# A change to a kernel

A Trainium2 kernel in raw Bass. Each change is traced through the code before it is run; then its result is given, and at the end why.

## The inputs

From the reference program:

~~~python
D_MODEL = 2048
BATCH = 1
SEQ = 256
DEPTH = 1
N_HEADS = 8
HEAD_DIM = 128
ATTN_W = N_HEADS * HEAD_DIM
MOBA_BLOCK = 256
MOBA_TOPK = 3
MOBA_QCHUNK = 64
N_BUCKETS = 32
MAX_DISTANCE = 128
LRU_W = D_MODEL // 2
LRU_BLOCKS = 8
LRU_BW = LRU_W // LRU_BLOCKS
LRU_CONV = 4
LRU_C = 8.0
SC_W = D_MODEL // 2
SC_CONV = 3
D_FF = 4 * D_MODEL
N_BRANCH = 3
EPS = 1e-6
IN_SPLITS = (ATTN_W, ATTN_W, ATTN_W, LRU_W, LRU_W, SC_W, SC_W, SC_W, N_BRANCH * D_MODEL)
N_IN = sum(IN_SPLITS)
SSD_WIDTH = D_MODEL // 2
SSD_HEAD_DIM = 64
SSD_HEADS = SSD_WIDTH // SSD_HEAD_DIM
SSD_GROUPS = 2
SSD_STATE = 128
SSD_CONV = 4
SSD_CHUNK = 128
ATT_WIDTH = D_MODEL - SSD_WIDTH
ATT_HEAD_DIM = 128
ATT_HEADS = ATT_WIDTH // ATT_HEAD_DIM
ATT_KV_HEADS = 4
IDX_HEADS = 16
IDX_HEAD_DIM = 64
IDX_TOPK_MAX = 256
Q_BLOCK = 128
D_FF_2 = 4 * D_MODEL
MIX_WIDTH = SSD_WIDTH + ATT_WIDTH
DT_COL_SCALE = 0.1
N_Z = SSD_WIDTH
N_BC = SSD_GROUPS * SSD_STATE
CONV_CH = SSD_WIDTH + 2 * N_BC
N_DT = SSD_HEADS
def setup_inputs(seed=0):
    out = dict(first_inputs(seed))
    for name, value in second_inputs(seed + 1).items():
        if name != "x":
            out[name + "_2"] = value
    return out
def setup_inputs(seed=0):
    import zlib
    import numpy as np
    out = dict(_drawn_inputs(seed))
    spreads = {}
    factors = {'gate_b': 6.342,
     'rel_table': 3.851,
     'lru_ba': 8.0,
     'lru_bx': 8.0,
     'conv_b_2': 6.881,
     'g_ssd_2': 4.582,
     'g_q_2': 8.0,
     'g_k_2': 8.0,
     'g_kidx_2': 5.306,
     'g_mlp_2': 3.439}
    for name, (base, spread) in spreads.items():
        noise = np.random.default_rng([zlib.crc32(name.encode()), seed]).standard_normal(out[name].shape)
        drawn = base * np.exp(spread * noise) if base else spread * noise
        out[name] = __import__('jax').numpy.asarray(drawn.astype(out[name].dtype))
    for name, factor in factors.items():
        out[name] = (out[name] * factor).astype(out[name].dtype)
    return out
~~~

## The kernel

This version passes the check below. Parts that the changes do not touch are left out, as marked.

~~~python
from contextlib import ExitStack
import numpy as np
import concourse.bass as bass
from concourse import mybir
F32 = mybir.dt.float32
F32R = mybir.dt.float32r
I32 = mybir.dt.int32
ALU = mybir.AluOpType
ACT = mybir.ActivationFunctionType
AX_X = mybir.AxisListType.X
ds = bass.ds
P = 128
T = 256
D = 2048
DT = D // P
KC = 8
CW = KC * P
NSLOT = 4
# ... lines 19 to 32 left out
MLP_CHUNKS = FF_GROUPS * 64
# ... lines 34 to 41 left out
CHUNKS = B_MLP2 + MLP_CHUNKS
# ... lines 43 to 46 left out
COLS = 512
# ... lines 48 to 69 left out
BLOCK_GROUPS = [(0, 0), (0, 1), (0, 2), (1, 0), (1, 1), (1, 2), (1, 3)]
SECOND_GROUPS = BLOCK_GROUPS[:-1]
N_BLOCK = 4
# ... lines 73 to 79 stand in the diff
BLOCK_COUNT = 0
for _l, _g in BLOCK_GROUPS:
    for _q in range(2 if (_l, _g) in SECOND_GROUPS else 1):
        BLOCK_PHASES.append((_l, _g, _q))
        for _j in BLOCK_STEPS[_q]:
            for _e in range(2):
                BLOCK_CHUNKS[(B_MLP2 if _l else B_MLP1) + 64 * _g + 32 + 16 * _q + 2 * BLOCK_ORDER[_q].index(_j) + _e] = (BLOCK_COUNT, _e)
            BLOCK_COUNT += 1
BLOCK_CHUNKS_AFTER = [sum(len(BLOCK_STEPS[q]) for _, _, q in BLOCK_PHASES[:r + 1]) for r in range(len(BLOCK_PHASES))]
class At:
    def __init__(self, base, *terms):
        self.base, self.terms = base, terms
    def plus(self, k):
        return At(self.base + k, *self.terms)
    def times(self, k):
        return At(self.base * k, *[(i, s * k) for i, s in self.terms])
    def value(self, k=0):
        v = self.base + k
        for i, step in self.terms:
            v = i * step + v
        return v
    def mod(self, n):
        assert all(s % n == 0 for _, s in self.terms)
        return self.base % n
    def div(self, n):
        assert all(s % n == 0 for _, s in self.terms)
        return At(self.base // n, *[(i, s // n) for i, s in self.terms])
    def least(self):
        return self.base
class Steps:
# ... lines 110 to 115 left out
    def wait(self, k=None, eng=None):
        (eng or self.eng).wait_ge(self.sem, self.rnd.times(self.per).value(self.k if k is None else k))
class Semaphores:
    def __init__(self, make):
# ... lines 120 to 124 left out
        self.hi_done = make("hi_done")
        self.lo_done = make("lo_done")
# ... lines 127 to 133 left out
        self.t_half = make("t_half")
        self.t_evac = make("t_evac")
# ... lines 136 to 139 left out
        self.rb_ready = make("rb_ready")
# ... lines 141 to 222 left out
        self.sums_step = make("sums_step")
        self.sums_made = make("sums_made")
        self.sums_hi = make("sums_hi")
        self.sums_lo = make("sums_lo")
        self.mixed_step = make("mixed_step")
# ... lines 228 to 234 stand in the diff
        self.m_added = make("m_added")
class HeadTiles:
    def __init__(self, take, k):
# ... lines 238 to 240 left out
def program(nc, x, x_rows, stream, gates, gateb, finalb, params, consts, onehot, table, bias_scratch, out):
    with ExitStack() as ctx:
# ... lines 243 to 254 left out
        raw_f = sb("raw", 3 * COLS + NSLOT * CW)[0]
        sums, raw = raw_f[:, 0:3 * COLS], raw_f[:, 3 * COLS:].rearrange("p (s c) -> p s c", s=NSLOT)
        whi = sb("whi", NSLOT * CW, F32R)[0].rearrange("p (s c) -> p s c", s=NSLOT)
        wlo = sb("wlo", NSLOT * CW, F32R)[0].rearrange("p (s c) -> p s c", s=NSLOT)
        X = sb("X", 2 * D)[0].rearrange("p (h c) -> p h c", h=2)
        a_w = sb("a_w", DT * 2 * T, F32R)[0].rearrange("p (m w) -> p m w", w=2 * T)
        a_hi, a_lo = a_w[:, :, 0:T], a_w[:, :, T:2 * T]
        b_f, at_b = sb("b_w", DT * 2 * T, F32R)
        b_w = b_f.rearrange("p (m w) -> p m w", w=2 * T)
# ... lines 264 to 301 left out
        rT, r1T, r2T, rrT, rsq = tsm[:, 26:28], tsm[:, 28:30], tsm[:, 30:32], tsm[:, 32:34], tsm[:, 34:36]
# ... lines 303 to 391 left out
        def tbanks(i, down=False):
            return (pS, pT) if i.mod(2) else (pO, pG) if down else (acc[0], acc[1])
        s = Semaphores(lambda name: ctx.enter_context(nc.semaphore(name)))
        x_landed = [ctx.enter_context(nc.semaphore(f"x_landed{k}")) for k in range(8)]
        landed = [ctx.enter_context(nc.semaphore(f"landed{k}")) for k in range(NSLOT)]
# ... lines 397 to 406 left out
        def phase(layer, g, q):
            return BLOCK_PHASES.index((layer, g, q)) if (layer, g, q) in BLOCK_PHASES else None
# ... lines 409 to 423 left out
        def _(sp):
            def load(c, slot):
                sp.dma_start(raw[:, slot, :], stream[ds(c, 1)].rearrange("a p c -> (a p) c")).then_inc(landed[slot], 16)
            sp.dma_start(par, params).then_inc(s.par_landed, 16)
            load(0, 0)
            for c in range(1, NSLOT):
                for k in (2 * c, 2 * c + 1):
                    sp.dma_start(xF[:, 2 * k:2 * k + 2, :], x[:, 2 * k:2 * k + 2, :]).then_inc(x_landed[k], 16)
                load(c, c)
# ... lines 433 to 444 stand in the diff
        def _(pool):
            for k in range(2):
                nc.gpsimd.memset(l1[k].xr[:, 0:3], 0.0)
                nc.gpsimd.memset(l1[k].cx[:, 0:2], 0.0)
            nc.gpsimd.memset(L, 0.0).then_inc(s.pads, 1)
            for n in range(NG):
                pool.wait_ge(s.lo_done, 5 + 2 * n)
                pool.dma_start(X[:, :, COLS * n:COLS * n + COLS], x_rows[:, :, COLS * n:COLS * n + COLS])\
# ... lines 453 to 467 left out
            for q in range(4):
                for n, g in enumerate(GATE_ORDER):
                    if q or n == 2:
                        pool.wait_ge(s.t_evac, 2 * G_Y + 12 * q + (-2, -8, 2)[n])
# ... lines 472 to 477 left out
            def add_columns(i, n):
                for h in range(2):
                    pool.wait_ge(s.t_evac, 2 * (i + n) + h + 1)
# ... lines 481 to 511 left out
        def _(act):
            A = nc.scalar.activation
            def prep(c):
# ... lines 515 to 517 left out
                slot = c.mod(NSLOT)
                act.wait_ge(landed[slot], c.div(NSLOT).times(16).value(16))
                if c.least() >= NSLOT:
                    act.wait_ge(s.mm_done, c.value(1 - NSLOT))
                k, second = (None, 0) if c.terms else BLOCK_CHUNKS.get(c.base, (None, 0))
                if second:
                    act.wait_ge(s.sums_made, k + 1)
                A(whi[:, slot, :], raw[:, slot, :], ACT.Copy).then_inc(s.hi_done, 1)
# ... lines 526 to 531 left out
            def square_x(i, n, base, part=0, ready=None):
                for h in range(2):
# ... lines 534 to 536 left out
                    if i is not None:
                        act.wait_ge(s.t_evac if ready is None else ready, (2 * i if ready is None else 2 * n) + h + 1)
# ... lines 539 to 619 left out
            def values(g):
                for h, ps in enumerate(tbanks(At(g))):
                    if h == 0:
                        act.wait_ge(s.t_half, g + 1)
                    else:
                        act.wait_ge(s.mm_done, 8 * g + 8)
                    act.wait_ge(s.rb_ready, 1)
                    A(l1_v[:, h, COLS * g:COLS * g + COLS], ps, ACT.Copy, scale=rT[:, h:h + 1]).then_inc(s.t_evac, 1)
# ... lines 628 to 657 left out
            def mix(q, first):
                c, i = q.times(36).plus(B_Y), q.times(6).plus(G_Y)
                def gates(c, i, slot, side=None, turn=False):
                    for j in range(8):
                        prep(c.plus(j))
                        if side is not None and j % 2 == 0:
                            side1(side + j // 2, At(7))
                        if turn and j == 2:
                            mix_hi(q.plus(-1))
                    for h in range(2):
                        act.wait_ge(s.t_evac, i.times(2).value(h + 1))
                        A(gate[slot][h], gate[slot][h], ACT.Tanh, scale=0.5).then_inc(s.gate_th, 1)
                def outs(c):
                    for j in range(4):
                        prep(c.plus(j))
                gates(c, i, 0, 0 if first else None, not first)
                gates(c.plus(8), i.plus(1), 1, 4 if first else None)
                outs(c.plus(16))
                outs(c.plus(20))
# ... lines 677 to 684 stand in the diff
                        square_x(G_OUT1 + n - 1, n - 1, 8)
                    prep(At(B_OUT1 + 8 * n + j))
                    if j == 2:
# ... lines 688 to 698 left out
            def drain_parts(layer, g, q):
                r = phase(layer, g, q)
                act.wait_ge(s.block_done, BLOCK_CHUNKS_AFTER[r])
                if layer and not g:
                    act.wait_ge(s.m_added, 8)
                if r and not g:
                    act.wait_ge(s.m_free, 4 * r)
                for n in range(4):
                    A(parts[q][n], (acc[0], acc[1], pV, pN)[n], ACT.Copy).then_inc(s.m_free, 1)
            def mlp(b, a, i0, layer, stage, gain, before):
                for g in range(FF_GROUPS):
                    p = block_group(layer, g)
                    def up(m):
                        n = m.plus(64 * layer + 16 * g)
                        c, e = m.times(2).plus(b + 64 * g), m.plus(a + 16 * g)
                        first = g == 0 and m.base == 0 and not m.terms
                        if first:
                            square_x(before, NG - 1, 8 + 24 * layer)
                            norm_hi(stage, NG - 1, gain)
                        prep(c)
                        act.wait_ge(s.mm_done, c.value(2))
                        if n.least() > 0:
                            act.wait_ge(s.up_dve, n.times(2).value())
                        apart(act)
                        A(t1, acc[e.mod(2)][:, T:2 * T], ACT.Copy).then_inc(s.up_copied, 1)
                        prep(c.plus(1))
                        act.wait_ge(s.up_dve, n.times(2).value(2))
                        apart(act)
                        part = block_tile(p, m)
                        A(tile(b_hi, m), even if part == 0 else t2, ACT.Copy).then_inc(s.hid_hi, 1)
                        if part == 1:
                            act.wait_ge(s.mixed_made, N_BLOCK * p + m.base // 2 + 1)
                            A(mixed_hi[:, m.base // 2, :], mixed, ACT.Copy).then_inc(s.mixed_hi, 1)
                    def down_pair(q):
                        c, i = b + 64 * g + 32 + 16 * q, i0 + 4 * g + 2 * q
# ... lines 734 to 759 stand in the diff
                        for j in range(8):
                            if last and layer == 0 and n and j in (0, 1):
                                square_x(i - 1, n - 1, 16, j, s.x2_done if j else None)
# ... lines 763 to 765 left out
                        if last and layer == 1 and n >= LATE_OUT:
                            if n == LATE_OUT and p is not None:
                                act.wait_ge(s.m_added, 16)
                            for r in range(n if n > LATE_OUT else 0, n + 1):
                                for h in range(2):
                                    act.wait_ge(s.t_evac, 2 * (i - n + r) + h + 1)
                                    act.dma_start(out[:, h, COLS * r:COLS * r + COLS], X[:, h, COLS * r:COLS * r + COLS])\
                                        .then_inc(s.out_landed, 16)
# ... lines 774 to 782 stand in the diff
                    if (layer, g) in SECOND_GROUPS:
                        down_pair(0)
                        down_pair(1)
# ... lines 786 to 793 left out
            def unit_half(u):
                unit_done(unit_end(u))
                if u == 0:
                    act.wait_ge(s.t_evac, 2 * G_K + 2)
# ... lines 798 to 857 left out
            act.wait_ge(s.t_half, G_K + 1)
# ... lines 859 to 897 left out
            for h, ps in enumerate((pO, pG)):
                if h == 0:
                    act.wait_ge(s.t_half, G_V + 1)
# ... lines 901 to 903 left out
                A(vtk[:, h, :], ps, ACT.Copy, scale=f1[:, h:h + 1]).then_inc(s.t_evac, 1)
# ... lines 905 to 972 left out
        def _(dve):
            V = nc.vector
            STT, TT, TS = V.scalar_tensor_tensor, V.tensor_tensor, V.tensor_scalar
            MUL, ADD, SUB, MAX, MIN = ALU.mult, ALU.add, ALU.subtract, ALU.max, ALU.min
            def prep(c):
                c = c.plus(LEAD)
                if c.least() >= CHUNKS:
# ... lines 980 to 989 stand in the diff
                    dve.wait_ge(s.sums_hi, k + 1)
                    TT(sums_lo[:, k % 2, :], sums, sums_hi[:, k % 2, :].bitcast(F32), SUB).then_inc(s.sums_lo, 1)
            def weight_sums(c, slot, k):
                for e in range(2):
                    dve.wait_ge(landed[slot + e], 16 * ((c + e) // NSLOT + 1))
# ... lines 995 to 997 left out
                b11, b21 = raw[:, slot, 0:COLS], raw[:, slot, COLS:]
                b12, b22 = raw[:, slot + 1, 0:COLS], raw[:, slot + 1, COLS:]
                d1, d2, d4 = (sums[:, COLS * e:COLS * e + COLS] for e in range(3))
                both = lambda first, step: bass.AP(raw_f.tensor, first, [list(raw_f.ap[0]), [step, 2], [1, COLS]])
                at = 3 * COLS + CW * slot
                TT(both(0, at + CW), both(at + CW, COLS), both(at, CW), SUB).then_inc(s.sums_step, 1)
                dve.wait_ge(s.sums_step, 2 * k + 1)
                TT(d2, b22, d1, SUB).then_inc(s.sums_step, 1)
                dve.wait_ge(s.sums_step, 2 * k + 2)
                TT(d4, b21, d2, SUB).then_inc(s.sums_made, 1)
# ... lines 1008 to 1014 left out
            def norm_lo(m, gain):
                dve.wait_ge(s.a_hi_ready, m + 1)
                STT(a_lo[:, m, :], xF[:, m, :], pcol(gain, m), a_hi[:, m, :].bitcast(F32), MUL, SUB).then_inc(s.a_ready, 1)
            def evac_tok(c, i, h, banks, op):
                if h == 0:
                    dve.wait_ge(s.t_half, i.value(1))
                else:
                    dve.wait_ge(s.mm_done, c.value(1))
                op(banks[h]).then_inc(s.t_evac, 1)
# ... lines 1024 to 1078 left out
            def attn_logits(n, b0, b1):
# ... lines 1080 to 1083 left out
                STT(L[:, 128:384], pS[:, 128:384], QK_SCALE, b1, MUL, ADD).then_inc(s.logits_ready, 1)
# ... lines 1085 to 1093 left out
            def attn_lo(n, dst, hi):
                dve.wait_ge(s.attn_hi, n.value(1))
                TT(dst, pO[:, 0:T], hi.bitcast(F32), SUB).then_inc(s.attn_ready, 1)
# ... lines 1097 to 1168 left out
            dve.nop(nofuse=True).then_inc(s.rb_ready, 1)
# ... lines 1170 to 1195 left out
            def mix_lo(q):
                for j in range(2):
# ... lines 1198 to 1200 left out
                    STT(b_lo[:, ds(m, 2), :], turn[j].rearrange("p (k t) -> p k t", t=T), 0.5,
                        b_hi[:, ds(m, 2), :].bitcast(F32), MUL, SUB).then_inc(s.mix_ready, 1)
            def mix(q, first):
                c, i = q.times(36).plus(B_Y), q.times(6).plus(G_Y)
                st = Steps(dve, s.mix_dve, 4, q)
                def gates(c, i, n, slot, side=None, turn=False):
                    banks = pair_first if side == 0 else tbanks(i)
# ... lines 1208 to 1218 left out
                def outs(c, i, n, slot):
                    banks = tbanks(i)
                    for j in range(4):
                        if j == 3:
# ... lines 1223 to 1225 left out
                            for h in range(2):
# ... lines 1227 to 1229 left out
                                evac_tok(c.plus(3), i, h, banks, lambda ps: STT(dst, gate[slot][h], 1.0, ps, ADD, MUL))
                                if n:
                                    dve.wait_ge(s.t_evac, i.times(2).value(h + 1))
                                    st.step(TT(mixt[h], mixt[h], ytmp, ADD))
                        prep(c.plus(j))
                if first:
                    dve.wait_ge(s.rt_copied, 1)
                gates(c, i, 0, 0, 0 if first else None, not first)
                gates(c.plus(8), i.plus(1), 1, 1, 4 if first else None)
                outs(c.plus(16), i.plus(2), 0, 0)
                outs(c.plus(20), i.plus(3), 1, 1)
# ... lines 1241 to 1248 stand in the diff
                    for j in range(8):
                        c = At(b + 8 * n + j)
                        if j == 7:
                            for h in range(2):
                                evac_tok(c, i, h, tbanks(i), lambda ps: op(X[:, h, COLS * n:COLS * n + COLS], h, ps))
# ... lines 1254 to 1259 left out
            out_groups(B_OUT1, G_OUT1, 1, "g_mlp1", lambda xg, h, ps: TT(xg, xg, ps, ADD))
            def times_final(n):
                for h in range(2):
                    dve.wait_ge(s.ssq_done, 16 + 4 * n + h + 1)
                    xg = X[:, h, COLS * n:COLS * n + COLS]
                    TT(xg, xg, fgB[:, COLS * n:COLS * n + COLS], MUL).then_inc(s.x2_done, 1)
            def mixed_tiles(j, k, tiles):
                a11, a21, a12, a22 = even[:, 0:P], even[:, P:T], t2[:, 0:P], t2[:, P:T]
                s1, s2, s3, s4 = (mixed[:, P * e:P * e + P] for e in range(4))
# ... lines 1269 to 1272 left out
                TT(s3, a11, a21, SUB).then_inc(s.mixed_step, 1)
                dve.wait_ge(s.mixed_step, 3 * k + 2)
                TT(s2, s1, a11, SUB).then_inc(s.mixed_step, 1)
                dve.wait_ge(s.mixed_step, 3 * k + 3)
                TT(s4, a12, s2, SUB).then_inc(s.mixed_made, 1)
                dve.wait_ge(s.mixed_hi, k + 1)
                TT(mixed_lo[j], mixed, mixed_hi[:, j, :].bitcast(F32), SUB).then_inc(s.mixed_ready, 1)
            def part_sums(layer, g, q, banks):
                r = phase(layer, g, q)
                if banks[0] == 0:
                    dve.wait_ge(s.block_done, BLOCK_CHUNKS_AFTER[r])
                    dve.wait_ge(s.m_free, 4 * r)
                for n in banks:
                    ps, part = (acc[0], acc[1], pV, pN)[n], parts[q][n]
                    TT(part, ps, part, ADD).then_inc(s.m_free, 1)
            def part_mix(layer, q, f):
                c11, s1, s2, s3 = parts[q]
                last_g = max(g for l, g, e in BLOCK_PHASES if (l, e) == (layer, q))
                dve.wait_ge(s.m_free, 4 * phase(layer, last_g, q) + 4)
                TT(s2, s2, c11, ADD).then_inc(s.m_step, 1)
# ... lines 1293 to 1298 left out
            def part_add(q, f, e, evacs):
                c11, c22, c12, c21 = parts[q]
                dve.wait_ge(s.t_evac, evacs)
                dve.wait_ge(s.m_step, 4 * f + 4)
                for h, part in ((0, c12 if e else c11), (1, c22 if e else c21)):
                    n = 2 * q + e
                    xg = X[:, h, COLS * n:COLS * n + COLS]
                    STT(xg, part, rsq[:, h:h + 1], xg, MUL, ADD).then_inc(s.m_added, 1)
            def mlp(b, a, i0, layer, stage, gain):
                for g in range(FF_GROUPS):
                    p = block_group(layer, g)
                    def up(m):
                        n = m.plus(64 * layer + 16 * g)
                        c, e = m.times(2).plus(b + 64 * g), m.plus(a + 16 * g)
                        if g == 0 and m.base == 0 and not m.terms:
                            turned_lo(stage, NG - 1, gain)
                        prep(c)
                        if g == 0 and m.base == 1 and not m.terms:
                            total_squares(16 if layer == 0 else 40, 1, 2 if layer == 0 else 5)
                            rsqrt_tok(ss[:, 0, :], r2T)
                            TT(rsq, r2T, r2T, MUL).then_inc(s.rb_ready, 1)
                            dve.wait_ge(s.rb_ready, 2 if layer == 0 else 4)
                        dve.wait_ge(s.up_copied, n.value(1))
                        TT(t1, acc[e.mod(2)][:, 0:T], t1, ADD).then_inc(s.evacuated, 1)
                        dve.wait_ge(s.evacuated, e.value(1))
                        if n.least() > 0:
                            dve.wait_ge(s.hid_hi, n.value())
                        part = block_tile(p, m)
                        hidden = even if part == 0 else t2
                        STT(hidden, t1, 0.0, t1, MAX, MUL).then_inc(s.up_dve, 2)
                        prep(c.plus(1))
                        dve.wait_ge(s.hid_hi, n.value(1))
                        TT(tile(b_lo, m), hidden, tile(b_hi, m).bitcast(F32), SUB).then_inc(s.hid_ready, 1)
                        if part == 1:
# ... lines 1333 to 1356 stand in the diff
                        for j in range(8):
                            c = At(b + 64 * g + 32 + 8 * n + j)
                            if p is not None and n == 2 and j in (1, 2):
                                part_sums(layer, g, 0, (0, 1) if j == 1 else (2, 3))
                            if p is not None and n == 2 and j == 3:
                                part_mix(1, 0, 3)
                            if p is not None and n == 2 and j in (4, 5):
                                part_add(0, 3, j - 4, 2 * (i0 + 4 * g) + 4)
                            if j == 7:
                                for h in range(2):
                                    xg = X[:, h, COLS * n:COLS * n + COLS]
                                    evac_tok(c, i, h, tbanks(i, True), lambda ps: STT(xg, ps, rsq[:, h:h + 1], xg, MUL, ADD))
# ... lines 1369 to 1373 left out
                    fixed = 2 if p is None else 2 * N_BLOCK
                    ends = g == FF_GROUPS - 1
                    if ends:
                        fixed = 8
                    done = 2 * (i0 + 4 * g)
                    for m in range(fixed):
                        up(At(m))
                        if ends and m == 1:
                            drains_landed(dve, layer)
                            dve.wait_ge(s.t_evac, done)
# ... lines 1384 to 1387 left out
                                part_add(0, 0, m - 2, done)
                        if ends and m in (4, 5, 6):
                            if m == 4:
# ... lines 1391 to 1399 stand in the diff
                        down_pair(0)
                        if (layer, g) in SECOND_GROUPS:
                            down_pair(1)
                    if layer == 0 and g == FF_GROUPS - 1:
                        dve.wait_ge(s.fg_landed, 16)
                    for n in range(0 if p is None else 4 if (layer, g) in SECOND_GROUPS else 2, NG):
# ... lines 1406 to 1450 left out
            def conv_out(n, dst):
                dve.wait_ge(s.conv_tanh, n + 1)
                STT(dst, cth, 1.0, cv[n % 2], ADD, MUL).then_inc(s.conv_done, 1)
# ... lines 1454 to 1462 left out
            def attn_logits2(h):
# ... lines 1464 to 1467 left out
                STT(L[:, 128:384], pS[:, 128:384], qf[:, h, 1:2], score[:, 128:384], MUL, ADD).then_inc(s.logits_ready, 1)
# ... lines 1469 to 1480 left out
            def z_out(p):
                dve.wait_ge(s.z_tanh, p + 1)
                STT(zg[p], zt, 1.0, zr[:, p % 2, :], ADD, MUL).then_inc(s.z_done, 1)
# ... lines 1484 to 1493 left out
            def y_out(m):
# ... lines 1495 to 1497 left out
                STT(ysum, xs[:, m, :], pcol("d_skip", m), pV[:, 0:T], MUL, ADD).then_inc(s.ssd_skip, 1)
                dve.wait_ge(s.ssd_skip, m + 1)
                STT(yzt[m % 2], ysum, 0.5, zg[m], MUL, MUL).then_inc(s.y_done, 1)
            def y_lo(m):
                dve.wait_ge(s.gn_hi, m + 1)
                STT(b_lo[:, m, :], yzt[m % 2], pcol("g_ssd", m), b_hi[:, m, :].bitcast(F32), MUL, SUB).then_inc(s.gn_ready, 1)
# ... lines 1504 to 1517 left out
            TT(rrT, r2T, r1T, MUL).then_inc(s.rb_ready, 1)
            dve.wait_ge(s.rb_ready, 3)
# ... lines 1520 to 1539 left out
            for h, ps in enumerate((pO, pG)):
                TT(kt[:, h, :].rearrange("p (n c) -> p n c", n=4), ps.rearrange("p (n c) -> p n c", n=4),
                   kf[:, h, :].unsqueeze(2).to_broadcast([P, 4, 128]), MUL).then_inc(s.t_evac, 1)
# ... lines 1543 to 1566 left out
            STT(dt_x[:, 1, :], smt[:, 1, DT_ROW:DT_ROW + 16], f1[:, 1:2], par[:, o:o + 16], MUL, ADD).then_inc(s.sp_dve, 1)
# ... lines 1568 to 1572 left out
            STT(adt, dt_tok, -1.0, par[:, o:o + 16].unsqueeze(1).to_broadcast([P, 2, 16]), MUL, MUL).then_inc(s.adt_ready, 1)
# ... lines 1574 to 1654 left out
            def out_part(c, i, n, factor):
                for h in range(2):
                    xg = X[:, h, COLS * n:COLS * n + COLS]
# ... lines 1658 to 1679 left out
            for n in range(NG):
                for g in range(2):
# ... lines 1682 to 1688 left out
                    dve.wait_ge(s.t_evac, 2 * i if g else 2 * (G_OUT2 + n) + 2)
# ... lines 1690 to 1693 left out
        def _(pe):
            MM = nc.tensor.matmul
            def chunk_wide(c, a, wide, k0, start=True, late=None):
                slot, ps = c.mod(NSLOT), acc[a.mod(2)]
                pe.wait_ge(s.lo_done, c.value(1))
                if start and a.least() >= 2:
                    pe.wait_ge(s.evacuated, a.value(-1))
                for k in range(KC):
# ... lines 1702 to 1708 stand in the diff
                    if k % 2 == 0:
                        low()
                last.then_inc(s.mm_done, 1)
            def half_unit(c, u, half):
                if half == 0 and u >= 2:
                    pe.wait_ge(s.u_sum, u - 1)
                c, ps = At(B_L2 + c), unit_bank(u)
                slot = c.mod(NSLOT)
                pe.wait_ge(s.lo_done, c.value(1))
# ... lines 1718 to 1731 stand in the diff
                    if first and i.least() >= 2:
                        pe.wait_ge(s.t_evac, i.times(2).value(h - 3))
                    if units is not None:
                        pe.wait_ge(s.evacuated, units + h)
                    ps = banks[h]
                    for k in range(2):
                        hi, lo = (src[:, k0 + k, T * w + P * h:T * w + P * h + P] for w in range(2))
# ... lines 1739 to 1767 stand in the diff
                    if r:
# ... lines 1769 to 1782 stand in the diff
                for j in range(2):
                    for k in range(2):
                        for h in range(2):
                            if j == 0 and k == 0:
                                pe.wait_ge(*ready(h))
                            end = nc.tensor.transpose(turn[j][:, T * k + P * h:T * k + P * h + P], cols(h, 2 * j + k), ident)
                    end.then_inc(s.turned, 1)
            def turn_x(i, n, ready=None):
                turn_cols(lambda h, k: X[:, h, COLS * n + P * k:COLS * n + P * k + P],
                          lambda h: (s.t_evac, 2 * i + h + 1) if ready is None else (ready, 2 * n + h + 1))
# ... lines 1793 to 1798 left out
            def attn_scores(n, q, k):
# ... lines 1800 to 1802 left out
                MM(pS[:, 128:384], q[:, 128:256], k, start=True, stop=True).then_inc(s.scores_ready, 1)
# ... lines 1804 to 1808 left out
            def attn_pv(n, v0, v1):
# ... lines 1810 to 1813 left out
                MM(pO[:, 128:T], v1, PTs[:, T:384], start=False, stop=True).then_inc(s.pv_done, 1)
            def side1(j, t, p):
                b = l1[p]
                if j == 0:
                    pe.wait_ge(s.evacuated, t.times(L1_UNITS).value(L1_UNITS))
                    if t.least() == 0:
                        pe.wait_ge(s.t_evac, 2 * G_Y)
                    attn_scores(t, b.q, b.k)
                if j == 1:
# ... lines 1823 to 1826 left out
                    MM(pG[:, T:2 * T], w[:, 128:256], wk[:, 0, :], start=True, stop=True).then_inc(s.lru_pe, 1)
# ... lines 1828 to 1832 left out
            def spread(r, ready):
                pe.wait_ge(s.rb_ready, ready)
# ... lines 1835 to 1848 left out
            pe.wait_ge(s.t_evac, 2)
            for i in range(8):
                for j in range(L1_UNITS):
# ... lines 1852 to 1854 left out
                    if i == 0 and j == 0:
                        pe.wait_ge(s.oh_landed, 16)
                        pe.wait_ge(s.tab_landed, 16)
                        MM(pO, tab[0:33, :], oh[0:33, :], start=True, stop=True).then_inc(s.bias_ps, 1)
# ... lines 1859 to 1862 left out
            def mix(q, first):
                c, i = q.times(36).plus(B_Y), q.times(6).plus(G_Y)
                def gates(c, i, side=None, turn=False):
                    banks = pair_first if side == 0 else tbanks(i)
                    for j in range(8):
                        if side == 0 and j == 0:
                            pe.wait_ge(s.rt_copied, 1)
                        if side == 4 and j == 0:
                            pe.wait_ge(s.logits_ready, 8)
                            pe.wait_ge(s.pt_copied, 8)
                        chunk_tok(c.plus(j), i, banks, a_w, 2 * j, j == 0, j == 7)
                        if side is not None and j % 2:
                            side1(side + j // 2, At(7), 1)
                        if turn and j == 1:
                            if q.least() > 1:
                                pe.wait_ge(s.mix_ready, q.times(2).value(-2))
                            turn_mix(q.plus(-1))
                def outs(c, i, r):
                    banks = tbanks(i)
                    for j in range(4):
                        if first and j == 0:
                            if r == GATE_ORDER[0]:
                                pe.wait_ge(s.evacuated, 8 * L1_UNITS)
                            pe.wait_ge((s.attn_ready, s.lru_dve, s.sc_dve)[r], (8, 120, 40)[r])
                        chunk_tok(c.plus(j), i, banks, br_w[:, r], 2 * j, j == 0, j == 3)
                gates(c, i, 0 if first else None, not first)
                gates(c.plus(8), i.plus(1), 4 if first else None)
                outs(c.plus(16), i.plus(2), GATE_ORDER[0])
                outs(c.plus(20), i.plus(3), GATE_ORDER[1])
                gates(c.plus(24), i.plus(4))
# ... lines 1893 to 1900 stand in the diff
                    if n == 0:
                        pe.wait_ge(s.mix_ready, j + 1)
                    chunk_tok(At(B_OUT1 + 8 * n + j), i, tbanks(i), b_w, 2 * j, j == 0, j == 7)
# ... lines 1904 to 1910 left out
            def mlp(b, a, i0, layer, stage, before):
                pe.wait_ge(s.t_evac, 2 * before)
                for g in range(FF_GROUPS):
                    def up(m):
                        c, e = m.times(2).plus(b + 64 * g), m.plus(a + 16 * g)
                        first = g == 0 and m.base == 0 and not m.terms
                        chunk_wide(c, e, a_w, 0, late=16 * stage if first else None)
                        if first:
                            pe.wait_ge(s.a_ready, 16 * stage + 12)
                            turn_x(before, NG - 1)
# ... lines 1921 to 1932 stand in the diff
                            c, k, i = b + 64 * g + 32 + 16 * q + 2 * t, BLOCK_ORDER[q][t], i0 + 4 * g + 2 * q
                            if k in BLOCK_STEPS[q]:
                                block_step(c, k, i, g, layer, q)
                                continue
# ... lines 1937 to 1944 stand in the diff
                            if n == 0:
                                pe.wait_ge(s.hid_ready, 64 * layer + 16 * g + 2 * j + 2)
                            chunk_tok(At(b + 64 * g + 32 + 8 * n + j), i, tbanks(i, True), b_w, 2 * j, j == 0, j == 7)
# ... lines 1948 to 1952 left out
            def turn_k():
                pe.wait_ge(s.t_evac, 2 * G_K + 2)
# ... lines 1955 to 2035 left out
            for j in range(8):
                if j == 0:
                    pe.wait_ge(s.t_evac, 2 * G_K + 2)
# ... lines 2039 to 2050 left out
            for p in range(8):
                c, u = 50 + 4 * p, 17 + 2 * p
                half_unit(c, u, 0)
                if p == 0:
                    q_stat(3)
                    pe.wait_ge(s.conv_done, 4)
                    pe.wait_ge(s.t_evac, 2 * G_V + 2)
# ... lines 2058 to 2134 left out
def kernel(**inputs):
# ... lines 2136 to 2166 left out
    wide = lambda lo, hi: panels(np.ascontiguousarray(w2[:, lo:hi]))
# ... lines 2168 to 2218 left out
~~~

## The check

Each version is built for the chip and then run in the instruction-level simulator with its race detector on. The run must end, and the outputs must be finite and agree with the reference within bounds. A version can fail by a data race, a semaphore race, a deadlock, NaN or inf, wrong values, a read of memory that it has not written, or a refusal by the build. The simulator fills memory that was never written with NaN and refuses most reads of bytes that still belong to an earlier tile.

## Change 1, to the kernel above

~~~diff
--- before.py
+++ after.py
@@ -73,7 +73,7 @@
 LATE_OUT = 2
 NDRAIN = 6
 DRAINS = 8 * 3
-BLOCK_ORDER = ((4, 0, 5, 1, 6, 2, 7, 3), (4, 0, 5, 1, 6, 2, 3, 7))
+BLOCK_ORDER = ((4, 0, 1, 5, 2, 6, 3, 7), (4, 0, 1, 5, 2, 6, 3, 7))
 BLOCK_STEPS = ((0, 1, 2, 3), (0, 1, 2, 3))
 BLOCK_PHASES = []
 BLOCK_CHUNKS = {}
@@ -228,7 +228,6 @@
         self.mixed_made = make("mixed_made")
         self.mixed_hi = make("mixed_hi")
         self.mixed_ready = make("mixed_ready")
-        self.block_corner = make("block_corner")
         self.block_done = make("block_done")
         self.m_step = make("m_step")
         self.m_free = make("m_free")
@@ -433,12 +432,7 @@
             sp.dma_start(cst, consts[:, 0:384]).then_inc(s.cst_landed, 16)
             sp.dma_start(oh[0:33, :], onehot).then_inc(s.oh_landed, 16)
             sp.dma_start(tab[0:33, :], table).then_inc(s.tab_landed, 16)
-            whole = CHUNKS // NSLOT
-            with sp.Fori(1, whole) as i:
-                for k in range(NSLOT):
-                    sp.wait_ge(s.lo_done, i * NSLOT + (k - NSLOT + 1))
-                    load(i * NSLOT + k, k)
-            for c in range(whole * NSLOT, CHUNKS):
+            for c in range(NSLOT, CHUNKS):
                 sp.wait_ge(s.lo_done, c - NSLOT + 1)
                 load(c, c % NSLOT)
         @block.gpsimd
@@ -677,8 +671,8 @@
                 gates(c.plus(24), i.plus(4), 0)
                 outs(c.plus(32))
             mix(At(0), True)
-            with act.Fori(1, 4) as q:
-                mix(At(0, (q, 1)), False)
+            for q in range(1, 4):
+                mix(At(q), False)
             for n in range(NG):
                 for j in range(8):
                     if n and j == 0:
@@ -734,26 +728,16 @@
                         def column(e, h):
                             drain_bank(tbanks(At(i + e), True)[h], rsq[:, h:h + 1], s.t_evac)
                         for t in range(16):
-                            if q and t == 0 and not g:
-                                drain_parts(layer, g, 0)
-                            if q and t == 14 and not g:
-                                drain_parts(layer, g, 1)
-                            if q and t >= 14:
+                            if t == 14 and not g:
+                                drain_parts(layer, g, q)
+                            if t == 14 and not q:
+                                act.wait_ge(s.rb_ready, 4 if layer else 2)
+                                act.wait_ge(s.t_evac, 2 * i)
+                            if t >= 14:
                                 act.wait_ge(s.t_half, i + t - 13)
                                 column(t - 14, 0)
                                 act.wait_ge(s.mm_done, c + t + 1)
                                 column(t - 14, 1)
-                            if not q and t == 14:
-                                act.wait_ge(s.rb_ready, 4 if layer else 2)
-                                act.wait_ge(s.t_evac, 2 * i)
-                                act.wait_ge(s.t_half, i + 1)
-                                column(0, 0)
-                            if not q and t == 15:
-                                act.wait_ge(s.block_corner, p + 1)
-                                column(0, 1)
-                                act.wait_ge(s.t_half, i + 2)
-                                column(1, 0)
-                                column(1, 1)
                             prep(At(c + t))
                     def down(n, last):
                         c, i = At(b + 64 * g + 32 + 8 * n), i0 + 4 * g + n
@@ -774,9 +758,8 @@
                     fixed = 2 if p is None else 2 * N_BLOCK
                     for m in range(fixed):
                         up(At(m))
-                    with act.Fori(fixed // 2, 8 if p is None else 7) as j:
-                        up(At(0, (j, 2)))
-                        up(At(1, (j, 2)))
+                    for m in range(fixed, 16 if p is None else 14):
+                        up(At(m))
                     if p is not None:
                         up(At(14))
                         up(At(15))
@@ -980,10 +963,10 @@
                     return
                 slot = c.mod(NSLOT)
                 k, second = (None, 0) if c.terms else BLOCK_CHUNKS.get(c.base, (None, 0))
+                dve.wait_ge(s.hi_done, c.value(1))
+                TT(wlo[:, slot, :], raw[:, slot, :], whi[:, slot, :].bitcast(F32), SUB).then_inc(s.lo_done, 1)
                 if k is not None and not second:
                     weight_sums(c.base, slot, k)
-                dve.wait_ge(s.hi_done, c.value(1))
-                TT(wlo[:, slot, :], raw[:, slot, :], whi[:, slot, :].bitcast(F32), SUB).then_inc(s.lo_done, 1)
                 if second:
                     if k >= 2:
                         dve.wait_ge(s.block_done, k - 1)
@@ -1241,8 +1224,8 @@
                 gates(c.plus(24), i.plus(4), 2, 0)
                 outs(c.plus(32), i.plus(5), 2, 0)
             mix(At(0), True)
-            with dve.Fori(1, 4) as q:
-                mix(At(0, (q, 1)), False)
+            for q in range(1, 4):
+                mix(At(q), False)
             def out_groups(b, i0, stage, gain, op):
                 for n in range(NG):
                     i = At(i0 + n)
@@ -1333,24 +1316,15 @@
                             mixed_tiles(m.base // 2, N_BLOCK * p + m.base // 2, n.value(1))
                     def down_pair(q):
                         c, i = b + 64 * g + 32 + 16 * q, i0 + 4 * g + 2 * q
-                        def corner(e, h):
-                            n = 2 * q + e
-                            xg = X[:, h, COLS * n:COLS * n + COLS]
-                            STT(xg, tbanks(At(i + e), True)[h], rsq[:, h:h + 1], xg, MUL, ADD).then_inc(s.t_evac, 1)
                         for t in range(16):
-                            if q and g and t in (1, 2):
-                                part_sums(layer, g, 0, (0, 1) if t == 1 else (2, 3))
-                            if q and g and t in (14, 15):
-                                part_sums(layer, g, 1, (0, 1) if t == 14 else (2, 3))
-                            if (layer, g) not in SECOND_GROUPS and t == 14:
-                                dve.wait_ge(s.t_half, i + 1)
-                                corner(0, 0)
-                            if (layer, g) not in SECOND_GROUPS and t == 15:
-                                dve.wait_ge(s.block_corner, p + 1)
-                                corner(0, 1)
-                                dve.wait_ge(s.t_half, i + 2)
-                                corner(1, 0)
-                                corner(1, 1)
+                            if g and t >= 14 and (layer, g) in SECOND_GROUPS:
+                                part_sums(layer, g, q, (0, 1) if t == 14 else (2, 3))
+                            if t >= 14 and (layer, g) not in SECOND_GROUPS:
+                                n = t - 14
+                                for h in range(2):
+                                    xg = X[:, h, COLS * n:COLS * n + COLS]
+                                    evac_tok(At(c + t), At(i + n), h, tbanks(At(i + n), True),
+                                             lambda ps: STT(xg, ps, rsq[:, h:h + 1], xg, MUL, ADD))
                             prep(At(c + t))
                     def down(n, last):
                         i = At(i0 + 4 * g + n)
@@ -1391,9 +1365,8 @@
                                 part_mix(layer, 1, 2 if layer else 1)
                             else:
                                 part_add(1, 2 if layer else 1, m - 5, done)
-                    with dve.Fori(fixed // 2, 8 if p is None else 7) as j:
-                        up(At(0, (j, 2)))
-                        up(At(1, (j, 2)))
+                    for m in range(fixed, 16 if p is None else 14):
+                        up(At(m))
                     if p is not None:
                         up(At(14))
                         up(At(15))
@@ -1702,7 +1675,7 @@
                     if late is not None and k % 2 == 0:
                         pe.wait_ge(s.a_ready, late + k0 + k + 2)
                     wh, wl = (w[:, slot, P * k:P * k + P] for w in (whi, wlo))
-                    low = lambda: MM(ps[:, 0:T], wl, wide[:, k0 + k, 0:T], start=False, stop=False, skip_group_check=True)
+                    low = lambda: MM(ps[:, T * (k % 2):T * (k % 2) + T], wl, wide[:, k0 + k, 0:T], start=False, stop=False, skip_group_check=True)
                     if k % 2:
                         low()
                     last = MM(ps, wh, wide[:, k0 + k, :], start=start and k == 0, stop=not start and k == KC - 1, skip_group_check=True)
@@ -1718,14 +1691,14 @@
                 for k in range(KC):
                     wh, wl = (w[:, slot, P * k:P * k + P] for w in (whi, wlo))
                     m = 8 * half + k
-                    low = lambda: MM(ps[:, 0:T], wl, a_w[:, m, 0:T], start=False, stop=False, skip_group_check=True)
+                    low = lambda: MM(ps[:, T * (k % 2):T * (k % 2) + T], wl, a_w[:, m, 0:T], start=False, stop=False, skip_group_check=True)
                     if k % 2:
                         low()
                     last = MM(ps, wh, a_w[:, m, :], start=half == 0 and k == 0, stop=half == 1 and k == KC - 1, skip_group_check=True)
                     if k % 2 == 0:
                         low()
                 last.then_inc(s.mm_done, 1)
-            def chunk_tok(c, i, banks, src, k0, first, last, units=None, corner=False):
+            def chunk_tok(c, i, banks, src, k0, first, last, units=None):
                 slot = c.mod(NSLOT)
                 pe.wait_ge(s.lo_done, c.value(1))
                 for h in range(2):
@@ -1739,29 +1712,26 @@
                         wh, wl = (w[:, slot, COLS * k:COLS * k + COLS] for w in (whi, wlo))
                         MM(ps, hi, wh, start=first and k == 0, stop=False)
                         MM(ps, hi, wl, start=False, stop=False)
-                        end = MM(ps, lo, wh, start=False, stop=(last or (corner and h == 1)) and k == 1)
+                        end = MM(ps, lo, wh, start=False, stop=last and k == 1)
                     if last and h == 0:
                         end.then_inc(s.t_half, 1)
                 end.then_inc(s.mm_done, 1)
             def block_step(c, j, i, g, layer, q):
                 slot, k, p, r = c % NSLOT, BLOCK_CHUNKS[c][0], block_group(layer, g), phase(layer, g, q)
                 first, end_parts = j == BLOCK_STEPS[q][0], j == BLOCK_STEPS[q][-1]
-                last = end_parts and q == 0
                 d1, d2, d4 = ([w[:, k % 2, COLS * e:COLS * e + COLS] for w in (sums_hi, sums_lo)] for e in range(3))
                 s1, s2, s3, s4 = ([w[:, P * e:P * e + P] for w in (mixed_hi[:, j, :], mixed_lo[j])] for e in range(4))
                 a = lambda r, h: [b_w[:, 2 * j + r, T * w + P * h:T * w + P * h + P] for w in range(2)]
                 w = lambda e, r: [x[:, slot + e, COLS * r:COLS * r + COLS] for x in (whi, wlo)]
                 c11, c21 = tbanks(At(i), True)
                 c12 = tbanks(At(i + 1), True)[0]
-                def product(ps, left, right, fresh=False, last=last):
+                def product(ps, left, right, fresh=False, last=False):
                     MM(ps, left[0], right[0], start=fresh, stop=False)
                     MM(ps, left[0], right[1], start=False, stop=False)
                     return MM(ps, left[1], right[0], start=False, stop=last)
                 pe.wait_ge(s.mixed_ready, N_BLOCK * p + j + 1)
                 pe.wait_ge(s.lo_done, c + 1)
-                end = product(c11, a(1, 0), w(0, 1))
-                if last:
-                    end.then_inc(s.t_half, 1)
+                product(c11, a(1, 0), w(0, 1))
                 if first:
                     if q == 0:
                         pe.wait_ge(s.evacuated, (A_MLP2 if layer else A_MLP1) + 16 * g + 16)
@@ -1769,14 +1739,10 @@
                         pe.wait_ge(s.m_free, 4 * r)
                 product(acc[0], a(0, 0), w(0, 0), first, end_parts).then_inc(s.mm_done, 1)
                 pe.wait_ge(s.lo_done, c + 2)
-                end = product(c12, s4, w(1, 1))
-                if last:
-                    end.then_inc(s.t_half, 1)
+                product(c12, s4, w(1, 1))
                 product(pN, s3, w(1, 0), first, end_parts).then_inc(s.mm_done, 1)
                 pe.wait_ge(s.sums_lo, k + 1)
-                end = product(c21, a(1, 1), d4)
-                if last:
-                    end.then_inc(s.block_corner, 1)
+                product(c21, a(1, 1), d4)
                 product(acc[1], s1, d1, first, end_parts)
                 product(pV, s2, d2, first, end_parts).then_inc(s.block_done, 1)
             def turn_cols(cols, ready):
@@ -1893,8 +1859,8 @@
                 outs(c.plus(32), i.plus(5), GATE_ORDER[2])
             mix(At(0), True)
             mix(At(1), False)
-            with pe.Fori(2, 4) as q:
-                mix(At(0, (q, 1)), False)
+            for q in range(2, 4):
+                mix(At(q), False)
             for n in range(NG):
                 i = At(G_OUT1 + n)
                 for j in range(8):
@@ -1921,12 +1887,11 @@
                         chunk_wide(c.plus(1), e, a_w, 8, start=False, late=16 * stage if first else None)
                     p = block_group(layer, g)
                     if g and (layer, g - 1) in BLOCK_GROUPS:
-                        pe.wait_ge(s.m_free, 4 * phase(layer, g - 1, 1 if (layer, g - 1) in SECOND_GROUPS else 0) + 4)
+                        pe.wait_ge(s.m_free, 4 * phase(layer, g - 1, 1) + 2)
                     up(At(0))
                     up(At(1))
-                    with pe.Fori(1, 8) as j:
-                        up(At(0, (j, 2)))
-                        up(At(1, (j, 2)))
+                    for m in range(2, 16):
+                        up(At(m))
                     pairs = 0 if p is None else 2 if (layer, g) in SECOND_GROUPS else 1
                     for q in range(pairs):
                         for t in range(8):
@@ -1937,8 +1902,7 @@
                             if q == 0:
                                 pe.wait_ge(s.hid_ready, 64 * layer + 16 * g + 2 * k + 2)
                             for e in range(2):
-                                chunk_tok(At(c + e), At(i + e), tbanks(At(i + e), True), b_w, 2 * k, t == 0, t == 7,
-                                          corner=q == 0 and t == 6 and e == 1)
+                                chunk_tok(At(c + e), At(i + e), tbanks(At(i + e), True), b_w, 2 * k, t == 0, t == 7)
                     for n in range(2 * pairs, NG):
                         i = At(i0 + 4 * g + n)
                         for j in range(8):
~~~

### Trace

1. The hunks, in order.
- `BLOCK_ORDER`: block steps move to t = 1, 2, 4, 6 for both q. The semaphore `block_corner` goes.
- SP: the `Fori` of loads becomes a Python loop over `raw` slots, with waits on `lo_done`.
- ACT: `mix` is unrolled. `down_pair` drains both columns at t = 14 and 15 for each q (`m_free`, `t_half`, `mm_done`, `t_evac`). `up` is unrolled.
- DVE `prep`: the `wlo` subtraction with its `lo_done` increment moves in front of `weight_sums`.
- DVE: `mix` and `up` are unrolled. `corner` goes, and `part_sums` sits at t = 14 and 15 of its own q.
- PE: `low` alternates between the halves of the bank. `chunk_tok` and `block_step` lose the early `t_half` and `block_corner` increments. The `m_free` wait becomes `4 * phase(...) + 2`. Loops are unrolled.

2. Order of block steps. With `(4, 0, 1, 5, 2, 6, 3, 7)` the blocks 0..3 use chunk offsets 2, 4, 8, 12 of a pair, each with its successor. `BLOCK_CHUNKS` is built from `BLOCK_ORDER[_q].index(_j)`, so it follows. Offsets are even, so a pair stays in slots (0,1) or (2,3) if the base is a multiple of four; B_MLP1 is on a left-out line, but the old order also used even offsets. Entry t = 0 is k = 4 and t = 7 is k = 7, both plain, so `t == 0` still opens the banks and `t == 7` closes them. This closes.

3. SP loop. The old loop ran i from 1, k from 0, waiting for `i*4 + k - 3`; chunk 4 waited for `lo_done` 1. The new one waits for `c - NSLOT + 1`: c = 4 gives 1, c = 100 gives 97, the last gives CHUNKS - 3. The same values come out. The only wait of SP before it overwrites a `raw` slot is this `lo_done` count.

4. Unrolled `mix` and `up`. `q` = 1..3 as `At(q)` gives the same numbers as `At(0, (q, 1))`. `up` for m = 8..13 on a block group, or 2..15 otherwise, has no terms, but `first` needs base 0 and the DVE's square total needs base 1. Neither is met from m = 2. `block_tile` is left out; m = 14 and 15 were already plain `At`. Closed as far as printed.

5. `low` into the other half. For odd k the product goes to columns 256..511. `evacuated` comes from `TT(t1, acc[e.mod(2)][:, 0:T], t1, ADD)`, where `t1` is the copy of `[T:2T]`. The sum of both halves is what is used, so the split of the correction does not alter it. Bits: k = 0 runs the wide matmul with `start=True` before `low`, so `low` accumulates. `half_unit` is alike; its evacuation is left out.

6. ACT and DVE drains. At t = 14, `drain_parts` waits for `block_done` of the phase, whose last step is at chunk offsets 12 and 13. Has the operand side been fed by then? ACT has issued `prep` through c + 13, and the DVE runs `LEAD` ahead, so PE can reach it. Then `t_half >= i + 1` comes from `chunk_tok` at t = 7, e = 0, which needs chunk c + 14. Is ACT blocked before preparing it? `column` precedes `prep(At(c + t))`, but the prep function's `mm_done` wait `c.value(1 - NSLOT)` and the left-out lines before it (515-517) presumably add a lead; the old code had the same place for `t_half` at t = 14. No cycle is shown.

7. `m_free` wait of `+ 2`. For g-1 in `BLOCK_GROUPS`, g at most 3, the group (1,3) is never the predecessor, so `phase(..., 1)` is never None. `part_sums` increments in order acc[0], acc[1], pV, pN, as does `drain_parts`. With g at least 1, where this wait stands, `up` writes only `acc`; in a block group pN and pV are written in `block_step` after `pe.wait_ge(s.m_free, 4 * r)`, on the first step. This closes.

8. `prep` on the DVE. Now, for a first chunk c of a pair:
`dve.wait_ge(s.hi_done, c.value(1))`, then `TT(wlo[:, slot, :], raw[:, slot, :], ...).then_inc(s.lo_done, 1)`, then `weight_sums(c.base, slot, k)`. `weight_sums` reads `raw`: `TT(both(0, at + CW), both(at + CW, COLS), both(at, CW), SUB)` has `both(at, CW)`, whose first row is raw[slot, 0:512]; and `TT(d4, b21, d2, SUB)` reads `b21` = raw[slot, 512:1024]. The question is whether chunk c + 4 may land in that slot meanwhile.

9. Numbers. Take a first chunk c with slot 2. Its subtraction completes and `lo_done` becomes c + 1. SP, having issued load c + 3 on `lo_done >= c`, stands at `sp.wait_ge(s.lo_done, c + 1)` for load c + 4, slot (c + 4) % 4 = 2. The wait is met. `sp.dma_start(raw[:, slot, :], ...)` starts writing all 1024 columns of raw[2]. On the DVE three subtractions remain, with waits on `sums_step` between them; the first and third read raw[2]. No semaphore made after them is waited on by SP: `sums_made` is waited on by ACT only. Before the change, `weight_sums` stood before the `lo_done` increment, so in-order execution put its reads ahead of the release.

10. Could something else hold the load? The unseen lines 995-997 lie inside `weight_sums` on the DVE, and a wait there only delays the reads further. The Trainium skill's DMA page says that a DMA's queue gives no order other than its semaphore waits; the fixed cost of about 2 µs is timing, not ordering. The second chunk, c + 1, is safe: its subtraction, and so its `lo_done`, comes after the reads of raw[slot + 1]. For raw[slot] nothing closes the suspicion.

11. Weighing. The unrolling, the new order and the `+ 2` wait close. The release of raw[slot] before its last two readers occurs for every block step, on every schedule, as an unordered DMA write against VectorE reads. Values may well come out right because of DMA latency, but the race detector should report it at the first block chunk of the first MLP. The forecast is a data race on `raw`.

Verdict before the run: it fails with a data race (chance of passing: 4 in 100).

### Result

The version failed with a data race.

~~~text
RaceCondition: Single-core race (core 0)
WRITE(raw_49) without proper synchronization with prior op READ(raw_49) which is DVE instruction #906, but this WRITE is only synchronized with DVE instructions through #905. The current op is SDMA packets on HWDGE queue of SP (qSPDynamicHW) engines 0,1,2,3,4,5,6,7,8,9,10,11,12,13,14,15 (#352 on engine 0).
Prior Instruction I-9529 : DVE TensorTensor wait:S[landed3]>=1360 out=[dt.float32@raw_49_set:[[5632, 128], [4608, 2], [1, 512]]] in=[dt.float32@raw_49_set+4608:[[5632, 128], [1, 1024]], dt.float32@raw_49_set+3584:[[5632, 128], [1024, 2], [1, 512]]] op=AluOpType.subtract  update:S[sums_step]++1
Current Instruction I-859 :  SP DMACopy wait:S[lo_done]>=339 out=[dt.float32@raw_49_set+3584:[[5632, 128], [1, 1024]]] in=[dt.float32@stream_set+44826624:[[1024, 128], [1, 1024]]] queue=qSPDynamicHW mode=Copy oob_is_err=True cce_op=AluOpType.bypass single_packet=False ant_dge_precooked=True  update:S[landed2]+=16
~~~

## Trying a fix

Steps 8 and 9 found this: chunk 338's subtraction is DVE #905 and raises `lo_done` to 339; #906 still reads raw[2] at 3584 when SP loads chunk 342 there. SP must also wait for `sums_made`, which keeps the early `wlo` release.

~~~diff
--- before.py
+++ after.py
@@ -435,4 +435,7 @@
             for c in range(NSLOT, CHUNKS):
                 sp.wait_ge(s.lo_done, c - NSLOT + 1)
+                k, second = BLOCK_CHUNKS.get(c - NSLOT, (None, 0))
+                if k is not None and not second:
+                    sp.wait_ge(s.sums_made, k + 1)
                 load(c, c % NSLOT)
         @block.gpsimd
~~~

`sums_made` k + 1 follows the third subtraction, which itself waits for the first two, so all reads of raw[slot] precede the load. The second chunk's slot stays covered by its own `lo_done`. No cycle is visible: `weight_sums` needs chunk c + 1, which SP loads before chunk c + 4. The left-out waits in `weight_sums` likely concern earlier blocks only. The remaining risk is a fault in the new drains or bank waits that this race hid. Chance of passing: 86 in 100.

The patched version passed the check.

The run confirms that SP's added `sums_made` wait removes the reported race with every other hunk kept; no hunk was tested alone, and the patched version was not run on a chip. The patch cures the fault: its count covers the third subtraction, the last reader of the slot. It gives up only the earlier reload of a first chunk's slot; `wlo` is still released early. "Likely" marked a guess at left-out waits in `weight_sums`.

## Why change 1 failed

The deciding rule comes from the code and the message: a load may reuse a slot last read by another engine's compute instruction only after a count covering that read. In the kernel before the change `weight_sums` stood before the `lo_done` increment on the in-order Vector queue, so that count covered its reads.

A chip would likely be harmed (not run). By the Trainium skill's vector formula, (1024+151)/0.96 plus (512+151)/0.96 is about 1.9 µs before the third subtraction starts, against about 0.6 µs for HWDGE's first byte.

The trace in hindsight. The forecast was right, for the real cause. Steps 8 and 9 decided it. Step 1 is false for `chunk_tok`: it loses only the `corner` argument, which set `stop`, and keeps its `t_half` increment; of the two, `block_step` alone loses increments. Step 3 is false in "the last gives CHUNKS - 3"; the last c is CHUNKS - 1, so the wait is CHUNKS - 4. Step 4 is false for PE in "m = 8..13 on a block group": PE unrolls `range(2, 16)` in every group, where m = 14 and 15 were not plain `At` before. On the DVE a layer's last group sets `fixed = 8`, so "2..15 otherwise" does not hold for layer 0's last group. Its "same numbers" holds for `value()` but not for `least()`, which returns the base: PE's `if q.least() > 1` wait on `mix_ready` is now emitted for q = 2 and 3. Step 4 also missed `if n.least() > 0` in `up`: in layer 0's first group ACT's wait on `up_dve` and the DVE's wait on `hid_hi` are now emitted for m = 8, 10 and 12 as well. Step 10 is false in "gives no order other than its semaphore waits": within one ring a later packet's write comes after an earlier packet's read, though this does not order a load behind Vector reads. Step 11's "may well come out right because of DMA latency" is doubtful by the timing above. Step 6 rested on left-out lines ("presumably add a lead"), as did step 4 on `block_tile`. The patched version passes with the other hunks kept, which in the simulator settles the doubts of steps 2 to 7 about order, unrolling, drains and the `+ 2` wait for that version as a whole.

To carry over. When an instruction that releases a buffer slot is moved earlier on its queue, list every access of that slot that now follows it on that queue and check that the waits before the refill still cover the last one.
